# A change to a kernel

A Trainium2 kernel in Tile. Each change is traced through the code before it is run; then its result is given, and at the end why.

## The inputs

From the reference program:

~~~python
D_MODEL = 1024
BATCH = 1
SEQ = 1024
DEPTH = 1
MIX_WIDTH = D_MODEL
RWKV_WIDTH = MIX_WIDTH // 2
RWKV_HEAD_DIM = 64
RWKV_HEADS = RWKV_WIDTH // RWKV_HEAD_DIM
RWKV_DECAY_LORA = 64
RWKV_AAA_LORA = 64
RWKV_GATE_LORA = 128
RWKV_GN_EPS = 64e-5
GLA_WIDTH = MIX_WIDTH - RWKV_WIDTH
GLA_HEADS = 4
GLA_DV = GLA_WIDTH // GLA_HEADS
GLA_DK = GLA_DV // 2
GLA_KEY_WIDTH = GLA_HEADS * GLA_DK
GLA_GATE_LORA = 16
GLA_GATE_TEMP = 16.0
GLA_CHUNK = 64
CONV_WIDTH = 3
PLE_DIM = 256
D_FF = -(-8 * D_MODEL // (3 * 256)) * 256
NORM_EPS = 1e-6
RWKV_SPLITS = (RWKV_WIDTH, 2 * RWKV_WIDTH, 3 * RWKV_WIDTH,
               3 * RWKV_WIDTH + 2 * RWKV_DECAY_LORA,
               3 * RWKV_WIDTH + 2 * RWKV_DECAY_LORA + RWKV_AAA_LORA)
RWKV_IN_WIDTH = RWKV_SPLITS[-1] + RWKV_GATE_LORA
GLA_SPLITS = (2 * GLA_KEY_WIDTH + GLA_WIDTH, 2 * GLA_KEY_WIDTH + 2 * GLA_WIDTH)
GLA_IN_WIDTH = GLA_SPLITS[-1] + 2 * GLA_GATE_LORA
IN_WIDTH = RWKV_IN_WIDTH + GLA_IN_WIDTH
GRID_W = 64
def setup_inputs(seed=0):
    out = dict(first_inputs(seed))
    for name, value in second_inputs(seed + 1).items():
        if name != "x":
            out[name + "_2"] = value
    return out
def setup_inputs(seed=0):
    import zlib
    import numpy as np
    out = dict(_drawn_inputs(seed))
    spreads = {}
    factors = {'rwkv_ln_b': 5.857,
     'gla_a_up': 3.0,
     'ple_gate_b': 8.0,
     'ctx_2': 6.264,
     'c_ctx_2': 3.003,
     'b_ada_2': 3.407,
     'norm1_g_2': 8.0,
     'norm2_g_2': 22.074,
     'dw_bias_2': 36.919,
     'conv_ln_g_2': 51.803,
     'conv_ln_b_2': 47.371,
     'rpb_2': 25.1,
     'final_g_2': 21.769}
    for name, (base, spread) in spreads.items():
        noise = np.random.default_rng([zlib.crc32(name.encode()), seed]).standard_normal(out[name].shape)
        drawn = base * np.exp(spread * noise) if base else spread * noise
        out[name] = __import__('jax').numpy.asarray(drawn.astype(out[name].dtype))
    for name, factor in factors.items():
        out[name] = (out[name] * factor).astype(out[name].dtype)
    return out
~~~

## The kernel

This version passes the check below. Parts that the changes do not touch are left out, as marked.

~~~python
import math
from collections import deque
from contextlib import ExitStack
from itertools import chain
import numpy as np
import concourse.bass as bass
import concourse.tile as tile
from concourse import mybir
F32 = mybir.dt.float32
F32R = mybir.dt.float32r
I32 = mybir.dt.int32
AF = mybir.ActivationFunctionType
# ... lines 13 to 16 left out
T = 1024
D = 1024
KT = 8
# ... lines 20 to 34 left out
    off = 0
    for n, w in spec:
        VEC[n] = (off, w)
        off += w
    return off
NV = _vec_layout()
ROWS = ["ln_w", "gla_norm", "norm_mix_pre", "final_g"]
# ... lines 42 to 48 stand in the diff
        off += w
    return off
NC_ = _cst_layout()
LEVELS = (32, 16, 8, 4, 2, 1)
def host_consts():
    c = np.zeros((128, NC_), np.float32)
    def put(n, a):
        o, w = CST[n]
        c[:, o:o + w] = a
# ... lines 58 to 70 stand in the diff
    t = np.arange(64)[None]
    put("mstrict", s < t)
    put("mincf", s <= t)
    put("mincb", s + t <= 63)
    lev = np.zeros((128, 6, 64))
    for li, m in enumerate(LEVELS):
        lev[:, li] = (s // (2 * m) == t // (2 * m)) & (s // m != t // m)
    put("glev", lev.reshape(128, 384))
    return c
def host_rope():
    n = 16
    inv = (10000.0 ** (-np.arange(n, dtype=np.float32) / np.float32(n))).astype(np.float32)
    t = np.arange(T)
    rp = (t // 64).astype(np.float32)
    cp = (t % 64).astype(np.float32)
    ch = np.arange(128) % 64
    fr = inv[ch % 16]
# ... lines 88 to 94 stand in the diff
    out = np.full((H, 128, 896), np.float32(-1e30), rpb.dtype)
    qr, qc = np.meshgrid(np.arange(16), np.arange(8), indexing="ij")
    qr, qc = qr.reshape(-1), qc.reshape(-1)
    off = 0
    for j, blocks in ((3, (2, 3, 4)), (0, (0, 1)), (7, (6, 7))):
        cols = j * 8 + qc
        cs = np.clip(cols - 8, 0, 48)
        for b in blocks:
            kr, kc = qr, b * 8 + qc
            dr = kr[None] - qr[:, None]
            dc = kc[None] - cols[:, None]
            ok = ((kr[None] >= rs[qr][:, None]) & (kr[None] < rs[qr][:, None] + 8)
                  & (kc[None] >= cs[:, None]) & (kc[None] < cs[:, None] + 16))
            qi, ki = np.nonzero(ok)
# ... lines 109 to 111 left out
def host_arrays(I):
    g = {k: np.asarray(v) for k, v in I.items()}
    f = np.float32
    vec = np.zeros((128, NV), f)
    def put(n, a):
        o, w = VEC[n]
        vec[:, o:o + w] = np.asarray(a).reshape(w, 128).T
# ... lines 119 to 121 left out
    mup = np.zeros(15 * 128, f)
# ... lines 123 to 146 left out
    rows = np.zeros((len(ROWS), 1024), f)
# ... lines 148 to 153 left out
    cos, sin = host_rope()
# ... lines 155 to 165 left out
class Kern:
    def __init__(self, tc, I, out, dbg=None, stop=None):
        self.tc, self.nc, self.I, self.out = tc, tc.nc, I, out
        self.dbg = dbg or {}
        self.stop = stop
    def ld(self, out, in_):
        return self.nc.sync.dma_start(out=out, in_=in_)
    def st(self, out, in_, eng=None):
        return (eng or self.nc.sync).dma_start(out=out, in_=in_)
    def v(self, n, i=0, rows=slice(0, 128)):
        o, w = VEC[n]
        return self.vec[rows, o + i:o + i + 1]
# ... lines 178 to 185 left out
    def mm(self, out, lhsT, rhs, start=True, stop=True):
        return self.nc.tensor.matmul(out=out, lhsT=lhsT, rhs=rhs, start=start, stop=stop)
    def gemm3(self, out, pairs, first=True, last=True):
        n = 3 * len(pairs)
        i = 0
        for (lh, ll), (rh, rl) in pairs:
            for a, b in ((lh, rh), (lh, rl), (ll, rh)):
                self.mm(out, a, b, start=(first and i == 0), stop=(last and i == n - 1))
                i += 1
    def act(self, out, in_, func=AF.Copy, scale=1.0, bias=None, accum=None):
        kw = {}
        if bias is not None:
            kw["bias"] = bias
        if accum is not None:
            kw["accum_out"] = accum
        return self.nc.scalar.activation(out=out, in_=in_, func=func, scale=scale, **kw)
    def tt(self, out, a, b, op=ALU.mult, eng=None):
        return (eng or self.nc.vector).tensor_tensor(out=out, in0=a, in1=b, op=op)
    def ts(self, out, a, s1, op0=ALU.mult, s2=None, op1=None, eng=None):
        kw = dict(op1=op1) if op1 is not None else {}
        return (eng or self.nc.vector).tensor_scalar(out=out, in0=a, scalar1=s1, scalar2=s2, op0=op0, **kw)
    def stt(self, out, a, s, b, op0=ALU.mult, op1=ALU.mult):
        return self.nc.vector.scalar_tensor_tensor(out=out, in0=a, scalar=s, in1=b, op0=op0, op1=op1)
    def split(self, wh, wl, w):
        self.nc.scalar.copy(out=wh, in_=w)
        self.tt(wl, w, wh.bitcast(F32), ALU.subtract)
    def weights(self, pool, src, shape, name, bufs=None, sbufs=None):
# ... lines 213 to 219 left out
    def rstd(self, pool, ss, n, eps, name="rstd"):
# ... lines 221 to 227 left out
        self.tt(r, m, mh, ALU.pow, eng=self.nc.gpsimd)
        return r
    def dump(self, name, src):
        if name in self.dbg:
            self.st(self.dbg[name], src)
    def to_ct(self, ps, xn, t, xh, xl):
        for k0 in range(0, KT, 4):
            pt = ps.tile([128, 4, 128], F32, name="pt", tag="pt")
            for k in range(4):
                self.nc.tensor.transpose(out=pt[:, k], in_=xn[:, (k0 + k) * 128:(k0 + k + 1) * 128], identity=self.c("ident"))
            o = xh[:, k0:k0 + 4, t * 128:(t + 1) * 128]
            self.nc.scalar.copy(out=o, in_=pt)
            self.tt(xl[:, k0:k0 + 4, t * 128:(t + 1) * 128], pt, o.bitcast(F32), ALU.subtract)
    def normed(self, sp, x, w, eps=1e-6):
# ... lines 242 to 246 left out
        self.stt(xn, x, r, w)
        return xn
    def run(self):
        tc, nc = self.tc, self.nc
        with ExitStack() as es:
            const = es.enter_context(tc.tile_pool(name="const", bufs=1))
            self.const = const
# ... lines 254 to 260 stand in the diff
            nc.vector.memset(self.mhalf, -0.5)
            self.gE = const.tile([128, 2, 4, 16], F32, name="gE")
            dt = lambda shape, name: self.dr.tile(shape, F32, name=name)
            self.dO = [dt([16, 128, 4, 640], f"dO{d}") for d in range(2)]
            self.dV = [dt([T, 512], f"dV{d}") for d in range(2)]
            self.dBG = dt([T, 2, 512], "dBG")
            self.dY = dt([T, D], "dY")
            self.dH1 = dt([128, 8, T], "dH1")
            self.dH2 = dt([128, 8, T], "dH2")
            self.dH3 = dt([128, 8, T], "dH3")
            self.dcat = dt([128, 4, T], "dcat")
            self.mod = const.tile([128, 48], F32, name="mod")
            self.modc = const.tile([128, 16], F32, name="modc")
            self.dgq = dt([128, 2, T], "dgq")
            self.dgk = dt([128, 2, T], "dgk")
            self.dgv = dt([T, 512], "dgv")
            self.dgc = dt([128, 2, 2, T], "dgc")
            self.dgg = dt([T, 512], "dgg")
# ... lines 279 to 283 left out
    def z_phase(self):
        tc, nc, I = self.tc, self.nc, self.I
# ... lines 286 to 289 left out
        with ExitStack() as es:
            big = left.enter_context(tc.tile_pool(name="zbig", bufs=1, side="left"))
            ps = left.enter_context(tc.tile_pool(name="zps", bufs=3, space=PSUM, side="left"))
            xh = big.tile([128, KT, T], F32R, name="xh")
            xl = big.tile([128, KT, T], F32R, name="xl")
            wp = left.enter_context(tc.tile_pool(name="zw", bufs=1, side="left"))
            with tc.tile_pool(name="zx", bufs=3, side="right") as sp, tc.tile_pool(name="zpt", bufs=4, space=PSUM, side="right") as pt:
# ... lines 297 to 305 left out
            sp = es.enter_context(tc.tile_pool(name="zs", bufs=1, side="right"))
# ... lines 307 to 342 left out
            def shift(zp, ci, hf, out):
# ... lines 344 to 365 left out
            ident = self.c("ident")
# ... lines 367 to 379 left out
                    p = px.tile([128, 512], F32, name="pg", tag="pa", bufs=2)
# ... lines 381 to 386 left out
            mstrict = self.c("mstrict")
# ... lines 388 to 556 left out
            def front(n):
# ... lines 558 to 596 left out
                rows = lambda dram: [dram[hf * 512:(hf + 1) * 512, 256 * h + 64 * p_:256 * h + 64 * p_ + 64].rearrange("(t q) c -> q t c", q=128) for h in range(2)]
# ... lines 598 to 646 left out
    def rwkv(self, es):
# ... lines 648 to 650 left out
        sp = es.enter_context(tc.tile_pool(name="rs", bufs=2, side="right"))
# ... lines 652 to 668 left out
        def step(n, d):
            c = n if d == 0 else 15 - n
            o = ops.pop((d, n))
            zz = Z.pop((d, n))
            z, uz = zz[:, 0], zz[:, 1]
            pr = ps.tile([128, 4, 64], F32, name="rpr", tag="ru", bufs=2)
            for h in range(2):
                for p in range(4):
                    self.mm(pr[64 * h:64 * h + 64, p], o[:, p, 64 * h:64 * h + 64], z[:, 4 * h + p])
            gz = sp.tile([128, 4, 64], F32, name="gz", tag=f"gz{d}", bufs=1)
            for h in range(2):
                hp = slice(64 * h, 64 * h + 64)
                self.tt(gz[hp], z[hp, 4 * h:4 * h + 4], self.gE[hp, d, :, c].unsqueeze(2).to_broadcast([64, 4, 64]), eng=pool)
            rs = sp.tile([128, 4, 64], F32, name="rsb", tag=f"rsb{d}", bufs=1)
            nc.scalar.copy(out=rs, in_=pr)
            pu = ps.tile([128, 4, 64], F32, name="rpu", tag="ru", bufs=2)
            for h in range(2):
                for p in range(4):
                    hp = slice(64 * h, 64 * h + 64)
                    self.mm(pu[hp, p], o[:, p, 448 + 128 * h:512 + 128 * h], rs[:, p])
            for h in range(2):
                hp = slice(64 * h, 64 * h + 64)
                self.act(uz[hp, 4 * h:4 * h + 4], pu[hp], AF.Copy, scale=-1.0)
            pz = ps.tile([128, 4, 64], F32, name="rpz", tag="pz", bufs=2)
            py = ps.tile([128, 4, 64], F32, name="rpy", tag="py")
            for h in range(2):
                for p in range(4):
                    hp = slice(64 * h, 64 * h + 64)
                    self.mm(pz[hp, p], o[:, p, 128 + 192 * h:192 + 192 * h], uz[:, 4 * h + p])
            for h in range(2):
                for p in range(4):
                    ho = slice(64 - 64 * h, 128 - 64 * h)
                    self.mm(py[ho, p], o[:, p, 192 + 64 * h:256 + 64 * h], uz[:, 4 * h + p], start=True, stop=False)
                    self.mm(py[ho, p], o[:, p, 384 + 128 * h:448 + 128 * h], z[:, 4 * h + p], start=False, stop=True)
            if n < 15:
                load(d, n + 1)
                zn = Z[d, n + 1][:, 0]
                for h in range(2):
                    hp = slice(64 * h, 64 * h + 64)
                    self.tt(zn[hp, 4 * h:4 * h + 4], pz[hp], gz[hp], ALU.add)
            if c not in seen:
                nc.scalar.copy(out=Y[:, c], in_=py)
                seen.add(c)
            else:
                self.tt(Y[:, c], py, Y[:, c], ALU.add)
                finish(c)
        def finish(c):
            y = Y[:, c]
            bg = sp.tile([128, 2, 4, 64], F32, name="fbg", tag="fbg", bufs=4)
            rows = lambda dram: dram[c * 64:c * 64 + 64, 0:512].rearrange("s (p h i) -> s h p i", h=2, i=64)
# ... lines 719 to 749 left out
    def gla(self, es):
        tc, nc = self.tc, self.nc
        pool = nc.gpsimd
        sp = es.enter_context(tc.tile_pool(name="gs", bufs=1, side="left"))
        ps = es.enter_context(tc.tile_pool(name="gps", bufs=1, space=PSUM, side="left"))
        glev = sp.tile([128, 6 * 64], F32, name="glev")
        self.ld(glev, self.I["cst"][:, CST["glev"][0]:])
        glev = glev.bitcast(I32).rearrange("p (l s) -> p l s", s=64)
        nw = sp.tile([128, 128], F32, name="gnw")
        self.ld(nw, self.rowb("gla_norm", 128))
        ch = lambda ap: ap.rearrange("p (c s) -> p c s", s=64)
        for u in range(2):
# ... lines 762 to 767 left out
            V = sp.tile([128, 8, 256], F32, name="gv")
# ... lines 769 to 774 left out
            for d in range(2):
                c3 = ch(cu[:, d])
                last = c3[:, :, 63:64] if d == 0 else c3[:, :, 0:1]
# ... lines 778 to 787 left out
                        nc.tensor.transpose(out=pt[:, i], in_=kf[:, t * 128:(t + 1) * 128], identity=self.c("ident"))
# ... lines 789 to 813 left out
            for li, m in enumerate(LEVELS):
# ... lines 815 to 817 left out
                K, Q = kq[:, 0], kq[:, 1]
                for d in range(2):
                    c4 = bv(cu[:, d])
                    qs, ks = (1, 0) if d == 0 else (0, 1)
# ... lines 822 to 828 left out
                mask = glev[:, li].unsqueeze(1).to_broadcast([128, 8, 64])
# ... lines 830 to 837 left out
            for g in range(4):
# ... lines 839 to 846 left out
                for h in range(2):
                    hp = slice(64 * h, 64 * h + 64)
                    pi = ps.tile([128, 2, 128], F32, name="gpi", tag="gp", bufs=3)
                    for e in range(2):
                        for cc in range(2):
                            c = 2 * (2 * g + e) + cc
                            dd = [d for d in range(2) if (c > 0, c < 15)[d]]
                            for d in dd:
                                self.mm(pi[64 * cc:64 * cc + 64, e], qe[hp, d, c * 64:c * 64 + 64], S[hp, d, c], start=(d == dd[0]), stop=(d == dd[-1]))
# ... lines 856 to 859 left out
                nc.vector.tensor_reduce(out=ss, in_=sq.rearrange("p a b c -> p (a b) c"), axis=AX.X, op=ALU.add)
                rr = self.rstd(sp, ss, 128, 1e-6, "g")
                gt = sp.tile([128, 2, 2, 128], F32, name="ggt", tag="ggt")
                rows = lambda dram, o_: dram[g * 256:(g + 1) * 256, o_ + u * 256:o_ + u * 256 + 256].rearrange("(e q) c -> q e c", q=128)
                fl = lambda a: a.rearrange("p e h c -> p e (h c)")
                f4 = lambda a: a.rearrange("p e h c -> p (e h) c")
                self.ld(fl(gt), rows(self.dgg, 0))
                self.tt(f4(gt), f4(gt), nw.unsqueeze(1).to_broadcast([128, 4, 128]), eng=pool)
                self.tt(f4(o), f4(o), rr.unsqueeze(2).to_broadcast([128, 4, 128]))
                self.tt(o, o, gt)
                self.st(rows(self.dY, 512), fl(o))
                if "y_gla" in self.dbg:
                    self.st(rows(self.dbg["y_gla"], 0), fl(o))
    def wload(self, src):
        s, h, l = self.pg.get(), self.pg.get(True), self.pg.get(True)
        self.ld(s.f.rearrange("p (k f) -> p k f", f=src.shape[-1]), src)
        self.split(h.r, l.r, s.f)
        self.pg.put(s)
        return h, l
    def wcol(self, w, c0):
        return self.wload(w[:, c0:c0 + 128].rearrange("(k p) f -> p k f", p=128))
    def wrow(self, w, r0):
# ... lines 882 to 893 stand in the diff
        while live:
            live = False
            for it, n in ((a, na), (b, nb)):
                for _ in range(n):
                    if next(it, self) is not self:
                        live = True
    def sumsq(self, src, n=KT):
        s = [None, None]
        for k in range(n):
            q, i = self.pg.half(), k % 2
            self.act(q.f, src(k), AF.Square)
            if s[i] is None:
# ... lines 906 to 913 left out
    def rbank(self, s, n, eps):
        b = self.bk.popleft()
        ones = self.c("ones")
        for g in range(2):
            for t in range(4):
                for i in range(2):
                    t0 = t * 128 + 64 * g
                    self.mm(b[64 * g:64 * g + 64, 2 * t:2 * t + 2], s[i].f[:, t0:t0 + 64], ones[:, 0:2], start=(i == 0), stop=(i == 1))
        self.pg.drop(*s)
        r = self.rstd(self.sm, b[:, 0:8:2], n, eps)
        self.bk.append(b)
        e = self.pg.half()
        self.nc.vector.tensor_copy(out=e.f.rearrange("p (t j) -> p t j", j=128), in_=r.unsqueeze(2).to_broadcast([128, 4, 128]))
        b = self.bk.popleft()
        for t in range(4):
            ts_ = slice(t * 128, (t + 1) * 128)
            self.nc.tensor.transpose(out=b[:, ts_], in_=e.f[:, ts_], identity=self.c("ident"))
        self.pg.drop(e)
        return b
    def norm_post(self, acc, hs, w, resid):
        s = self.sumsq(lambda k: acc[k].f[:, hs])
        yield
        R = self.rbank(s, D, 1e-6)
        yield
        for k in range(KT):
            r, free, eng = resid(k)
            t = self.pg.half()
            self.stt(t.f, acc[k].f[:, hs], self.v(w, k), R)
            if eng is None:
                self.tt(acc[k].f[:, hs], t.f, r, ALU.add)
            else:
                self.padd(acc[k].f[:, hs], t.f, r)
            self.pg.drop(t)
# ... lines 947 to 953 stand in the diff
        yield
        for k in range(KT):
            t = self.pg.half()
            self.stt(t.f, acc[k].f[:, hs], scale[:, k:k + 1], R)
# ... lines 958 to 965 stand in the diff
    def mlp(self, before, x, w1s, w2, nf, head, activate, evac, side, half_done):
        H = [slice(0, 512), slice(512, 1024)]
        W, hid, D2, done = {}, {}, {}, {}
        def up(f, h):
            if f not in W:
                W[f] = [self.wcol(w, f * 128) for w in w1s]
                hid[f] = (self.pg.get(True), self.pg.get(True))
            bs = []
            for w in W[f]:
                b = self.bk.popleft()
                self.dot(b, w, x, H[h])
                bs.append(b)
            a = self.pg.half()
            activate(a, bs)
            self.bk.extend(bs)
            self.parts(hid[f], H[h], a.f)
            self.pg.drop(a)
            done[f] = done.get(f, 0) + 1
            if done[f] == 2:
                for w in W.pop(f):
                    self.pg.put(*w)
                for _ in range(2):
                    next(side, None)
        def down(g, h):
# ... lines 990 to 993 left out
            for ch in range(KT):
                b = self.bk.popleft()
                self.gemm3(b, [((D2[f][0].r[:, ch * 128:(ch + 1) * 128], D2[f][1].r[:, ch * 128:(ch + 1) * 128]),
                                (hid[f][0].r[:, H[h]], hid[f][1].r[:, H[h]])) for f in fs])
                evac(ch, H[h], b, g == 0)
                self.bk.append(b)
                yield
# ... lines 1001 to 1032 left out
        for _ in down(g, 0):
# ... lines 1034 to 1041 left out
    def ada(self):
        nc, I = self.nc, self.I
# ... lines 1044 to 1049 left out
        for cb in range(12):
# ... lines 1051 to 1064 left out
            for _, m, a in todo:
                b = self.bk.popleft()
                for g in range(2):
                    for j in range(4):
                        self.mm(b[64 * g:64 * g + 64, 2 * j:2 * j + 2], a.f[:, j * 128 + 64 * g:j * 128 + 64 * g + 64], ones[:, 0:2])
                self.tt(m[:, 4 * cb:4 * cb + 4], b[:, 0:8:2], self.vec[:, bo + 4 * cb:bo + 4 * cb + 4], ALU.add)
                self.bk.append(b)
                self.pg.drop(a)
            yield
    def context(self):
        nc, I = self.nc, self.I
        ident = self.c("ident")
        sC = self.sm.tile([128, 8], F32, name="sC", bufs=1)
        self.stt(sC, self.modc[:, 8:16], 1.0, self.vs("norm1_g"), ALU.add, ALU.mult)
        ch, cl = [self.pg.get(True) for _ in range(2)], [self.pg.get(True) for _ in range(2)]
        for t in range(2):
            x, q = self.pg.get(), self.pg.get()
            self.ld(x.f, I["ctx"][t * 128:(t + 1) * 128])
            ss = self.sm.tile([128, 1], F32, name="css")
            self.act(q.f, x.f, AF.Square, accum=ss)
            self.pg.put(q)
            self.ts(x.f, x.f, self.rstd(self.sm, ss, D, 1e-6), ALU.mult)
            for g in range(2):
                b = self.bk.popleft()
                for k in range(4):
                    nc.tensor.transpose(out=b[:, k * 128:(k + 1) * 128], in_=x.f[:, (4 * g + k) * 128:(4 * g + k + 1) * 128], identity=ident)
# ... lines 1091 to 1093 left out
                self.bk.append(b)
                v = lambda a: a.rearrange("p (k t) -> p k t", t=256)[:, :, t * 128:(t + 1) * 128]
                m3 = m.f.rearrange("p (k t) -> p k t", t=128)
                nc.scalar.copy(out=v(ch[g].r), in_=m3)
                self.tt(v(cl[g].r), m3, v(ch[g].f), ALU.subtract)
                self.pg.drop(m)
            self.pg.put(x)
# ... lines 1101 to 1124 stand in the diff
    def dumph(self, name, x, hs):
        if name in self.dbg:
            for k in range(len(x)):
                self.st(self.dbg[name][:, k, hs], x[k].f[:, hs])
    def back_phase(self):
        tc, nc, I = self.tc, self.nc, self.I
        pool = nc.gpsimd
        H = [slice(0, 512), slice(512, 1024)]
        ident = self.c("ident")
        parts, banks = [], []
        for st, side, n, nb in ((self.right, "right", 27, 5), (self.left, "left", 16, 3)):
            st.close()
            m = st.enter_context(tc.tile_pool(name="mem" + side, bufs=1, side=side))
            parts.append((m, n))
            if side == "right":
                self.sm = st.enter_context(tc.tile_pool(name="sm", bufs=4, side=side))
            b = st.enter_context(tc.tile_pool(name="bank" + side, bufs=1, space=PSUM, side=side))
            banks += [b.tile([128, 512], F32, name=f"{side}{i}") for i in range(nb)]
        self.pg = Pages(parts, 12)
        self.bk = deque(banks)
        pg, bk = self.pg, self.bk
        x = [(pg.get(True), pg.get(True)) for _ in range(KT)]
        acc = [pg.get() for _ in range(KT)]
        rest = self.out_proj(x, acc)
        sides = self.ada()
        def silu_mul(a, bs):
            self.act(a.f, bs[0], AF.Silu)
            self.tt(a.f, a.f, bs[1])
        def add(ch, hs, b, first):
            if first:
                nc.scalar.copy(out=acc[ch].f[:, hs], in_=b)
            else:
                self.tt(acc[ch].f[:, hs], b, acc[ch].f[:, hs], ALU.add)
        def ffn_done(h):
            hs = H[h]
# ... lines 1160 to 1173 left out
        for _ in sides:
# ... lines 1175 to 1177 left out
        acc = self.acc
# ... lines 1179 to 1185 left out
        def last(h):
            for t in range(4 * h, 4 * h + 4):
                ts_ = slice(t * 128, (t + 1) * 128)
                ss = self.sm.tile([128, 2], F32, name="fss")
                bs = []
# ... lines 1191 to 1209 left out
        for _ in rest:
            pass
    def out_proj(self, x, acc):
        nc, I, pg, bk = self.nc, self.I, self.pg, self.bk
        ident = self.c("ident")
        H = [slice(0, 512), slice(512, 1024)]
# ... lines 1216 to 1228 left out
        W = {}
# ... lines 1230 to 1264 left out
    def ple(self, before, x):
        nc, I, pg, bk = self.nc, self.I, self.pg, self.bk
        H = [slice(0, 512), slice(512, 1024)]
        pT = [self.wload(I["pT"][k * 128:(k + 1) * 128].unsqueeze(1)) for k in range(2)]
        pw = [self.wload(I["ple_proj"][k * 128:(k + 1) * 128].unsqueeze(1)) for k in range(2)]
        ge, W = [], {}
        def embed():
            for ch in range(KT):
                ge.append(pg.get())
                cs = slice(ch * 128, (ch + 1) * 128)
                for hs in H:
# ... lines 1276 to 1278 left out
                    bk.append(b)
                    yield
        def gate(c0, c1, h):
            for ch in range(c0, c1):
                if h == 0:
                    W[ch] = self.wcol(I["ple_gate"], ch * 128)
                b, g = bk.popleft(), pg.half()
                self.dot(b, W[ch], x, H[h])
                self.act(g.f, b, AF.Sigmoid, bias=self.v("ple_gate_b", ch))
                self.tt(ge[ch].f[:, H[h]], ge[ch].f[:, H[h]], g.f)
                bk.append(b)
                pg.drop(g)
                if h == 1:
                    pg.put(*W.pop(ch))
                yield
        def norm(h):
            hs = H[h]
            if h == 0:
                self.sA = self.sm.tile([128, 8], F32, name="sA", bufs=1)
                self.stt(self.sA, self.mod[:, 8:16], 1.0, self.vs("norm1_g"), ALU.add, ALU.mult)
            g = [e.f[:, hs] for e in ge]
            s = self.sumsq(lambda k: g[k])
            yield
            R = self.rbank(s, D, 1e-6)
            yield
            for k in range(KT):
                r = pg.half()
                self.ld(r.f, self.dH2[:, k, hs])
                self.stt(g[k], g[k], self.v("norm_ple", k), R)
                if k % 2:
                    self.padd(g[k], g[k], r.f)
                else:
                    self.tt(g[k], g[k], r.f, ALU.add)
                pg.drop(r)
                self.st(self.dH3[:, k, hs], g[k])
# ... lines 1314 to 1320 stand in the diff
        self.weave(before, embed(), 2, 1)
        for a in (*pT, *pw):
            pg.put(*a)
        for a in (gate(0, 2, 0), gate(0, 2, 1), gate(2, 8, 0)):
            for _ in a:
                pass
        self.weave(norm(0), chain(gate(2, 8, 1), self.context()), 5, 1)
        return norm(1)
    def attention(self, before, x):
        nc, I, pg, bk = self.nc, self.I, self.pg, self.bk
# ... lines 1331 to 1340 stand in the diff
                for i in range(i0, i0 + n):
                    if h == 0:
# ... lines 1343 to 1352 stand in the diff
                            pg.put(*w)
                    yield
        def conv(i, eng):
            dwk = self.vs("dwk")
            cv[i] = pg.get()
            self.ts(cv[i].f, glu[i].f, dwk[:, 60 + i:61 + i], ALU.mult, self.v("dwb", i), ALU.add)
            yield
            for j in range(31):
                if j == 15:
                    continue
                lo, hi = max(0, 15 - j), min(T, T + 15 - j)
                o, g, k = cv[i].f[:, lo:hi], glu[i].f[:, lo + j - 15:hi + j - 15], dwk[:, 4 * j + i:4 * j + i + 1]
                if eng is None:
                    self.stt(o, g, k, o, ALU.mult, ALU.add)
                else:
                    t = pg.get()
                    self.act(t.f[:, lo:hi], g, AF.Copy, scale=k)
                    self.tt(o, o, t.f[:, lo:hi], ALU.add, eng=eng)
                    pg.put(t)
                yield
            pg.put(glu.pop(i))
        def convs(ids, eng):
            for i in ids:
                for _ in conv(i, eng):
                    yield
        cgs = [convs((0, 2, 3), None), convs((1,), pool)]
        def step(n):
            for _ in range(n):
                next(cgs[0], None)
                if n != 1:
                    next(cgs[1], None)
        def proj(c0):
            w = self.wcol(I["w_in2"], c0)
# ... lines 1386 to 1392 stand in the diff
            yield None, None, o
# ... lines 1394 to 1436 stand in the diff
            qs = slice(j * 128, (j + 1) * 128)
            sw, sc = [bk.popleft() for _ in range(2)], [bk.popleft() for _ in range(2)]
            for h in range(2):
                self.mm(sw[h][:, :nk], qr.f[hp[h], qs], kr.f[hp[h], kb[0] * 128:kb[0] * 128 + nk])
            for h in range(2):
                self.mm(sc[h][:, :256], q.f[hp[h], qs], self.kc.f[hp[h], p * 256:(p + 1) * 256])
            Pw, Pc = [pg.half() for _ in range(2)], pg.half()
            for h in range(2):
                mx = self.sm.tile([128, 1], F32, name="mx")
                nc.vector.tensor_reduce(out=mx, in_=sc[h][:, :256], axis=AX.X, op=ALU.max)
                m2 = self.sm.tile([128, 1], F32, name="m2")
                w, c = Pw[h].f[:, :nk], Pc.f[:, h * 256:(h + 1) * 256]
                nc.vector.tensor_tensor_reduce(out=w, in0=sw[h][:, :nk], in1=bias[h].f[:, bo:bo + nk], scale=1.0, scalar=mx, op0=ALU.add, op1=ALU.max, accum_out=m2)
                self.ts(m2, m2, -1.0)
                l = self.sm.tile([128, 2], F32, name="l")
                self.act(w, w, AF.Exp, bias=m2, accum=l[:, 0:1])
                self.act(c, sc[h][:, :256], AF.Exp, bias=m2, accum=l[:, 1:2])
                r = self.sm.tile([128, 1], F32, name="lr")
# ... lines 1455 to 1459 left out
            return p, j, kb, Pw, Pc
        def turn(st):
            p, j, kb, Pw, Pc = st
            blocks = [Pw[h].f[:, i * 128:(i + 1) * 128] for i in range(len(kb)) for h in range(2)]
            blocks += [Pc.f[:, h * 256 + i * 128:h * 256 + (i + 1) * 128] for i in range(2) for h in range(2)]
            PT = []
            for g in range(0, len(blocks), 4):
                n = min(4, len(blocks) - g)
                b = bk.popleft()
                for i in range(n):
                    nc.tensor.transpose(out=b[:, i * 128:(i + 1) * 128], in_=blocks[g + i], identity=ident)
                t = pg.half()
                nc.scalar.copy(out=t.f[:, :n * 128], in_=b[:, :n * 128])
                bk.append(b)
                PT.append(t)
            pg.drop(*Pw, Pc)
# ... lines 1476 to 1488 stand in the diff
            bk.append(b)
        first = u_tiles(0, 3)
        def head():
            for _ in range(3):
# ... lines 1493 to 1500 stand in the diff
        for _ in first:
# ... lines 1502 to 1512 stand in the diff
            oT[p] = pg.get()
            for j in range(8):
                stages.append(soft(p, j, bias))
                next(nxt, None)
                step(2)
                if len(stages) > 1:
                    weigh(turn(stages.pop(0)))
                    step(1)
            for _ in nxt:
                pass
# ... lines 1523 to 1529 stand in the diff
            self.ld(o.f, self.dcat[:, p])
            if "att" in self.dbg:
                self.st(self.dbg["att"][:, p], o.f)
            for hs in H:
                self.parts(x[p], hs, o.f[:, hs])
            pg.put(o)
        o512 = self.sm.tile([128, 128], F32, name="o512", bufs=1)
        self.ts(o512, self.c("ones"), 1.0 / 512)
        for hs in H:
            b = bk.popleft()
            for i in range(4):
                self.mm(b, o512, cv[i].f[:, hs], start=(i == 0), stop=(i == 3))
            for i in range(4):
                self.tt(cv[i].f[:, hs], cv[i].f[:, hs], b, ALU.subtract)
            bk.append(b)
            R = self.rbank(self.sumsq(lambda k: cv[k].f[:, hs], 4), 512, 1e-6)
            for i in range(4):
                self.tt(cv[i].f[:, hs], cv[i].f[:, hs], R)
                self.act(cv[i].f[:, hs], cv[i].f[:, hs], AF.Silu, scale=self.v("clng", i), bias=self.v("clnb", i))
                self.parts(x[4 + i], hs, cv[i].f[:, hs])
            bk.append(R)
            self.dumph("cv", [cv[i] for i in range(4)], hs)
        pg.put(*[cv[i] for i in range(4)])
        self.acc = acc = [pg.get() for _ in range(KT)]
        sA2 = self.sm.tile([128, 8], F32, name="sA2", bufs=1)
        self.stt(sA2, self.mod[:, 32:40], 1.0, self.vs("norm2_g"), ALU.add, ALU.mult)
        W = {}
        def gemm(c0, c1, h):
            for ch in range(c0, c1):
                if h == 0:
                    W[ch] = self.wcol(I["w_out2"], ch * 128)
                r = pg.half()
                self.ld(r.f, self.dH3[:, ch, H[h]])
                b = bk.popleft()
# ... lines 1564 to 1586 left out
class Pages:
# ... lines 1588 to 1590 left out
        self.free, self.hfree = deque(range(len(self.pools))), deque(range(nh))
# ... lines 1592 to 1594 left out
    def get(self, r=False):
        slot = self.free.popleft()
        return self.new(self.pools[slot], slot, 1024, r, "page")
    def put(self, *bs):
        self.free.extend(b.slot for b in bs)
# ... lines 1600 to 1608 left out
    I = {n[3:]: nc.dram_tensor(n, a.shape, mybir.dt.from_np(a.dtype), kind="ExternalInput").ap() for n, a in arrays.items()}
# ... lines 1610 to 1614 left out
~~~

## The check

Each version is built for the chip and then run in the instruction-level simulator with its race detector on. The run must end, and the outputs must be finite and agree with the reference within bounds. A version can fail by a data race, a semaphore race, a deadlock, NaN or inf, wrong values, a read of memory that it has not written, or a refusal by the build. The simulator fills memory that was never written with NaN and refuses most reads of bytes that still belong to an earlier tile. Tile gives a tile its slot at its first write; tiles of one tag take their slots in the order in which the code first writes them, while other ready work may be reordered; a deadlock over slots is found when the kernel is built. The race detector takes semaphore waits and drains, with what follows from them, as order. Queue order serves between TensorE's matmuls and transposes, except in the row-tile case below; on another engine it does not order a compute instruction's write after an earlier compute instruction's read, whatever the distance. It also counts as data races, when nothing orders them, two engines on one PSUM bank and 32-partition quadrant, reads included; two matmuls from different row tiles of one tiling mode into one bank and quadrant; and two Pool instructions in which different Q7 cores both read or both write the same 16 partitions, the cores being counted from each operand's start partition. A wait on an engine's compute instruction covers its earlier compute instructions. Most reads of SBUF or PSUM bytes last written under another tensor's name are refused, padding included.

## Change 1, to the kernel above

~~~diff
--- before.py
+++ after.py
@@ -42,7 +42,7 @@
 CST = {}
 def _cst_layout():
     spec = [("ident", 128), ("bones", 128), ("ones", 128), ("ind", 2),
-            ("mstrict", 64), ("mincf", 64), ("mincb", 64), ("perm", 128), ("glev", 6 * 64)]
+            ("mstrict", 64), ("mincf", 64), ("mincb", 64), ("glev", 6 * 64)]
     off = 0
     for n, w in spec:
         CST[n] = (off, w)
@@ -58,13 +58,6 @@
     i = np.arange(128)
     put("ident", np.eye(128))
     put("bones", (i[:, None] // 64 == i[None] // 64))
-    perm = np.zeros((128, 128))
-    for m in range(128):
-        if m % 32 < 16:
-            perm[m, m + 16] = -1.0
-        else:
-            perm[m, m - 16] = 1.0
-    put("perm", perm.T)
     put("ones", 1.0)
     put("ind", (i[:, None] // 64 == np.arange(2)[None]))
     s = (i % 64)[:, None]
@@ -88,7 +81,7 @@
     pos = np.where((ch < 32)[:, None], rp[None], cp[None])
     ang = (pos * fr[:, None]).astype(np.float32)
     blk = lambda a: np.ascontiguousarray(a.astype(np.float32).reshape(128, 16, 8, 8).transpose(0, 2, 1, 3)).reshape(128, T)
-    return blk(np.cos(ang)), blk(np.sin(ang))
+    return blk(np.cos(ang)), blk(np.sin(ang) * np.where(ch % 32 < 16, -1.0, 1.0)[:, None])
 def host_bias(rpb):
     H = rpb.shape[0]
     rs = np.clip(np.arange(16) - 4, 0, 8)
@@ -254,7 +247,7 @@
             self.dr = es.enter_context(tc.tile_pool(name="dr", bufs=1, space=DRAM))
             self.vec = const.tile([128, NV], F32, name="vec")
             self.ld(self.vec, self.I["vec"])
-            nc_ = CST["perm"][0]
+            nc_ = CST["glev"][0]
             self.cst = const.tile([128, nc_], F32, name="cst")
             self.ld(self.cst, self.I["cst"][:, :nc_])
             self.mhalf = const.tile([128, 1], F32, name="mhalf")
@@ -882,12 +875,19 @@
         return self.wload(w[r0:r0 + 128].unsqueeze(1))
     def dot(self, out, w, x, hs, ks=range(KT), first=True, last=True):
         ks = list(ks)
-        self.gemm3(out, [((w[0].r[:, k * 128:(k + 1) * 128], w[1].r[:, k * 128:(k + 1) * 128]), (x[k][0].r[:, hs], x[k][1].r[:, hs])) for k in ks], first, last)
+        at = hs if callable(hs) else lambda a: a[:, hs]
+        self.gemm3(out, [((w[0].r[:, k * 128:(k + 1) * 128], w[1].r[:, k * 128:(k + 1) * 128]), (at(x[k][0].r), at(x[k][1].r))) for k in ks], first, last)
     def parts(self, o, hs, src, src2=None):
         self.nc.scalar.copy(out=o[0].r[:, hs], in_=src)
         self.tt(o[1].r[:, hs], src, o[0].f[:, hs], ALU.subtract)
     def padd(self, out, a, b):
         return self.tt(out, a, b, ALU.add, eng=self.nc.gpsimd)
+    @staticmethod
+    def blk(a, h):
+        return a.rearrange("p (b r c) -> p b r c", b=8, c=8)[:, :, 8 * h:8 * h + 8]
+    @staticmethod
+    def nat(a):
+        return a.rearrange("p (r b c) -> p b r c", b=8, c=8)
     def weave(self, a, b, na=2, nb=1):
         a, b = iter(a), iter(b)
         live = True
@@ -947,7 +947,8 @@
             free()
             yield
         self.bk.append(R)
-    def norm_pre(self, x, acc, hs, scale, shift=None):
+    def norm_pre(self, x, acc, hs, scale, shift=None, view=None, order=lambda a: a):
+        view = view or (lambda a: a[:, hs])
         s = self.sumsq(lambda k: acc[k].f[:, hs])
         yield
         R = self.rbank(s, D, 1e-6)
@@ -958,8 +959,8 @@
             if shift is None:
                 self.parts(x[k], hs, t.f)
             else:
-                self.act(x[k][0].r[:, hs], t.f, AF.Identity, bias=shift[:, k:k + 1])
-                self.stt(x[k][1].r[:, hs], t.f, shift[:, k:k + 1], x[k][0].f[:, hs], ALU.add, ALU.subtract)
+                self.act(view(x[k][0].r), order(t.f), AF.Identity, bias=shift[:, k:k + 1])
+                self.stt(view(x[k][1].r), order(t.f), shift[:, k:k + 1], view(x[k][0].f), ALU.add, ALU.subtract)
             self.pg.drop(t)
             yield
         self.bk.append(R)
@@ -1101,24 +1102,29 @@
             yield
         self.kc, self.vc = self.pg.get(), self.pg.get()
         col = lambda a, k: a[k // 4].r[:, (k % 4) * 256:(k % 4 + 1) * 256]
-        for i in range(8):
-            w = self.wcol(I["w_in2"], 512 + 128 * i)
-            b = self.bk.popleft()
-            ks = lambda a, k: a.r[:, k * 128:(k + 1) * 128]
-            self.gemm3(b[:, 0:256], [((ks(w[0], k), ks(w[1], k)), (col(ch, k), col(cl, k))) for k in range(KT)])
-            self.pg.put(*w)
-            if i < 4:
-                nc.scalar.copy(out=self.kc.f[:, i * 256:(i + 1) * 256], in_=b[:, 0:256])
-                self.bk.append(b)
-            else:
+        for c in range(2):
+            bs = [self.bk.popleft() for _ in range(2)]
+            for g in range(4):
+                w = self.wload(I["w_in2"][g * 256:(g + 1) * 256, 512 + 512 * c:1024 + 512 * c].rearrange("(k p) f -> p k f", p=128))
+                wk = lambda k: [a.r[:, k * 512:(k + 1) * 512] for a in w]
+                for t in range(2):
+                    ts_ = slice(t * 128, (t + 1) * 128)
+                    self.gemm3(bs[t], [((col(ch, 2 * g + k)[:, ts_], col(cl, 2 * g + k)[:, ts_]), wk(k)) for k in range(2)], g == 0, g == 3)
+                self.pg.put(*w)
+                yield
+            for t in range(2):
+                if c:
+                    nc.scalar.copy(out=self.vc.f[:, t * 512:(t + 1) * 512], in_=bs[t])
+                    self.bk.append(bs[t])
+                    continue
                 v = self.pg.half()
-                nc.scalar.copy(out=v.f[:, 0:256], in_=b[:, 0:256])
-                self.bk.append(b)
+                nc.scalar.copy(out=v.f, in_=bs[t])
+                self.bk.append(bs[t])
                 b = self.bk.popleft()
-                for t in range(2):
-                    nc.tensor.transpose(out=b[:, t * 128:(t + 1) * 128], in_=v.f[:, t * 128:(t + 1) * 128], identity=ident)
+                for i in range(4):
+                    nc.tensor.transpose(out=b[:, i * 128:(i + 1) * 128], in_=v.f[:, i * 128:(i + 1) * 128], identity=ident)
                 self.pg.drop(v)
-                nc.scalar.copy(out=self.vc.f.rearrange("p (t c) -> p t c", c=512)[:, :, (i - 4) * 128:(i - 3) * 128], in_=b[:, 0:256].rearrange("p (t c) -> p t c", c=128))
+                nc.scalar.copy(out=self.kc.f.rearrange("p (i t) -> p i t", t=256)[:, :, t * 128:(t + 1) * 128], in_=b.rearrange("p (i t) -> p i t", t=128))
                 self.bk.append(b)
             yield
         self.pg.put(*ch, *cl)
@@ -1314,7 +1320,7 @@
                 yield
             bk.append(R)
             self.dumph("h3", ge, hs)
-            for _ in self.norm_pre(x, ge, hs, self.sA, self.mod[:, 0:8]):
+            for _ in self.norm_pre(x, ge, hs, self.sA, self.mod[:, 0:8], lambda a: self.blk(a, h), self.nat):
                 yield
             if h:
                 pg.put(*ge)
@@ -1331,10 +1337,10 @@
         pool = nc.gpsimd
         ident = self.c("ident")
         H = [slice(0, 512), slice(512, 1024)]
-        glu, cv, oT, Q = {}, {}, {}, {}
-        def blk(a, h):
-            return a.rearrange("p (b r c) -> p r b c", b=8, c=8)[:, 8 * h:8 * h + 8]
-        nat = lambda a: a.rearrange("p (r b c) -> p r b c", b=8, c=8)
+        glu, cv, oT, Q, V = {}, {}, {}, {}, []
+        blk, nat = self.blk, self.nat
+        X = [lambda a, h=h: a.rearrange("p (b s) -> p b s", s=128)[:, :, 64 * h:64 * h + 64] for h in range(2)]
+        rows = lambda a: a.rearrange("p (b s) -> p b s", s=64)
         def u_tiles(i0, n):
             W = {}
             for h in range(2):
@@ -1343,10 +1349,12 @@
                         W[i] = [self.wcol(I["w_in2"], c0 + i * 128) for c0 in (2048, 1536)]
                         glu[i] = pg.get()
                     b, a = bk.popleft(), bk.popleft()
-                    self.dot(b, W[i][0], x, H[h])
-                    self.dot(a, W[i][1], x, H[h])
-                    self.act(glu[i].f[:, H[h]], b, AF.Sigmoid)
-                    self.tt(glu[i].f[:, H[h]], glu[i].f[:, H[h]], a)
+                    self.dot(rows(b), W[i][0], x, X[h])
+                    self.dot(rows(a), W[i][1], x, X[h])
+                    g = nat(glu[i].f[:, H[h]])
+                    v = lambda a: a.rearrange("p (b r c) -> p b r c", b=8, c=8)
+                    self.act(g, v(b), AF.Sigmoid)
+                    self.tt(g, g, v(a))
                     bk.extend((a, b))
                     if h == 1:
                         for w in W[i]:
@@ -1386,7 +1394,7 @@
             o = pg.get()
             for h in range(2):
                 b = bk.popleft()
-                self.dot(b, w, x, H[h])
+                self.dot(rows(b), w, x, X[h])
                 yield h, b, o
                 bk.append(b)
             pg.put(*w)
@@ -1394,43 +1402,43 @@
         def rope(src):
             dst = pg.get()
             for hs in H:
-                b = bk.popleft()
-                self.mm(b, perm, src.f[:, hs])
                 t = pg.half()
-                self.tt(t.f, b, sin.f[:, hs])
-                bk.append(b)
+                nc.vector.stream_shuffle(out=t.f, in_=src.f[:, hs], mask=[(i + 16) % 32 for i in range(32)])
+                self.tt(t.f, t.f, sin.f[:, hs], eng=pool)
                 self.tt(dst.f[:, hs], src.f[:, hs], cos.f[:, hs], eng=pool)
                 self.tt(dst.f[:, hs], dst.f[:, hs], t.f, ALU.add)
                 pg.drop(t)
             return dst
-        def qkv(p):
+        def values():
+            w = [self.wload(I["w_in2"][g * 256:(g + 1) * 256, 1024:1536].rearrange("(k p) f -> p k f", p=128)) for g in range(4)]
+            for j in range(8):
+                if j % 2 == 0:
+                    V.append(pg.get())
+                b = bk.popleft()
+                xb = lambda a: a.r[:, j * 128:(j + 1) * 128]
+                wk = lambda k: [a.r[:, k % 2 * 512:k % 2 * 512 + 512] for a in w[k // 2]]
+                self.gemm3(b, [((xb(x[k][0]), xb(x[k][1])), wk(k)) for k in range(KT)])
+                nc.scalar.copy(out=V[j // 2].f[:, H[j % 2]], in_=b)
+                bk.append(b)
+                yield
+            for a in w:
+                pg.put(*a)
+        def qk(p):
             for h, b, kx in proj(512 + p * 128):
                 if h is not None:
-                    nc.scalar.copy(out=blk(kx.f, h), in_=nat(b))
+                    nc.scalar.copy(out=X[h](kx.f), in_=rows(b))
                     yield
             kr = rope(kx)
             pg.put(kx)
             for h, b, qx in proj(p * 128):
                 if h is not None:
-                    self.act(blk(qx.f, h), nat(b), AF.Copy, scale=0.125)
+                    self.act(X[h](qx.f), rows(b), AF.Copy, scale=0.125)
                     yield
             qr = rope(qx)
-            for h, b, vx in proj(1024 + p * 128):
-                if h is not None:
-                    nc.scalar.copy(out=blk(vx.f, h), in_=nat(b))
-                    yield
-            v = pg.get()
-            for g in range(2):
-                b = bk.popleft()
-                for j in range(4):
-                    nc.tensor.transpose(out=b[:, j * 128:(j + 1) * 128], in_=vx.f[:, (4 * g + j) * 128:(4 * g + j + 1) * 128], identity=ident)
-                nc.scalar.copy(out=v.f[:, H[g]], in_=b)
-                bk.append(b)
-            pg.put(vx)
-            Q[p] = (qx, qr, kr, v)
+            Q[p] = (qx, qr, kr)
         hp = [slice(0, 64), slice(64, 128)]
         def soft(p, j, bias):
-            q, qr, kr, _ = Q[p]
+            q, qr, kr = Q[p]
             kb = [b for b in (j - 1, j, j + 1) if 0 <= b < 8]
             bo = 384 if j == 0 else 640 if j == 7 else 0
             nk = 128 * len(kb)
@@ -1476,13 +1484,12 @@
             return p, j, kb, PT
         def weigh(st):
             p, j, kb, PT = st
-            v = Q[p][3]
             b = bk.popleft()
             n = len(kb) + 2
             for i in range(n):
                 for h in range(2):
                     m = 2 * i + h
-                    vv = v.f[:, kb[i] * 128 + 64 * h:kb[i] * 128 + 64 * h + 64] if i < len(kb) else self.vc.f[:, (i - len(kb)) * 512 + p * 128 + 64 * h:(i - len(kb)) * 512 + p * 128 + 64 * h + 64]
+                    vv = V[kb[i] // 2].f[:, kb[i] % 2 * 512 + p * 128 + 64 * h:kb[i] % 2 * 512 + p * 128 + 64 * h + 64] if i < len(kb) else self.vc.f[:, (i - len(kb)) * 512 + p * 128 + 64 * h:(i - len(kb)) * 512 + p * 128 + 64 * h + 64]
                     self.mm(b[hp[h], 0:128], vv, PT[m // 4].f[:, (m % 4) * 128:(m % 4 + 1) * 128], start=(i == 0), stop=(i == n - 1))
             pg.drop(*PT)
             nc.vector.tensor_copy(out=oT[p].f.rearrange("p (r b c) -> p b r c", b=8, c=8)[:, j], in_=b[:, 0:128].rearrange("p (r c) -> p r c", c=8))
@@ -1493,8 +1500,6 @@
                 next(first)
                 yield
         self.weave(before, head(), 6, 1)
-        perm = self.sm.tile([128, 128], F32, name="perm", bufs=1)
-        self.ld(perm, I["cst"][:, CST["perm"][0]:CST["perm"][0] + 128])
         cos, sin = pg.get(), pg.get()
         self.ld(cos.f, I["cos"])
         self.ld(sin.f, I["sin"])
@@ -1502,11 +1507,13 @@
             pass
         for _ in u_tiles(3, 1):
             step(2)
-        for _ in qkv(0):
+        for _ in values():
+            step(2)
+        for _ in qk(0):
             step(2)
         stages = []
         for p in range(4):
-            nxt = qkv(p + 1) if p < 3 else iter(())
+            nxt = qk(p + 1) if p < 3 else iter(())
             bias = [pg.get() for _ in range(2)]
             for h in range(2):
                 self.ld(bias[h].f[:, :896], I["bias"][2 * p + h])
@@ -1523,7 +1530,7 @@
             weigh(turn(stages.pop(0)))
             self.st(self.dcat[:, p], oT[p].f)
             pg.put(*bias, *Q.pop(p), oT.pop(p))
-        pg.put(cos, sin, self.kc, self.vc)
+        pg.put(cos, sin, self.kc, self.vc, *V)
         step(96)
         for p in range(4):
             o = pg.get()
~~~

### Trace

**Step 1. The diff, hunk by hunk.**
- Constants: `perm` leaves `CST`; `sin` gains a sign for `ch % 32 < 16`; the resident `cst` load ends at `glev`.
- `dot` accepts a callable view. `blk` and `nat` become static, with order `p b r c`.
- `norm_pre` gains `view` and `order`, so x may be written through another pattern.
- `context`: two 512-column passes, weights of `[128, 2, 512]`, banks `bs`, pages `kc`, `vc`.
- `ple.norm`: passes `lambda a: self.blk(a, h)` and `self.nat`, so x is stored in block order.
- `u_tiles`, `proj`: read x through `X[h]`, write banks through `rows`.
- `rope`: `stream_shuffle` replaces the matmul with `perm`.
- `values` fills four pages `V`; `qk` makes three pages; `weigh` reads `V`; the final put adds `*V`.

**Step 2. Constants.** Is any user of `perm` left? `rope` no longer names it and its load is removed. `glev` is still last, so `CST["glev"][0]:` gives 384 columns. Sign: the old row m had -1 at m+16 for m % 32 < 16, so out[m] = -src[m+16]. The new path takes src[(m+16) % 32] within each 32-partition quadrant and multiplies by -sin there, +sin elsewhere. The products are equal. The shuffle goes SBUF to SBUF on VectorE, and the page titled VectorE: DVE Perf Modes in the Trainium skill lists `STREAM_SHUFFLE` for fp32 at 1×. The multiply on Pool then touches only SBUF (`t.f`, `sin.f`). Both hold.

**Step 3. The view arithmetic.** A 1024-column page as `(b r c)` with b = 8, c = 8 has r = 16, so column = 128b + 8r + c. `blk(a, h)` takes r in 8h..8h+7, shape 8×8×8. `nat(t.f)` on 512 columns is `(r b c)`, column 64r + 8b + c, permuted to b r c, also 8×8×8. For h = 0, b = 0 the written columns are 0–63; for b = 4 they are 512–575; for b = 7 they are 896–959. So half 0 now occupies columns in both halves of the page. `X[h]` slices `64h:64h+64` of every 128, the same set. Readers in `attention` agree with the writer.

**Step 4. Who reads x while `norm(0)` writes it?** The old write was `x[k][0].r[:, hs]`, columns 0–511 for h = 0. The caller is:
`self.weave(norm(0), chain(gate(2, 8, 1), self.context()), 5, 1)`.
`gate(2, 8, 1)` does `self.dot(b, W[ch], x, H[h])` with H[1] = 512–1023, on the same list `x` that `norm` hands to `norm_pre`. `dot` gets a slice there, so it reads columns 512–1023 plainly, which should still hold the earlier phase's x for tokens 512–1023. Does any gate call come after the first new write?

Steps of `norm(0)`: 1 sumsq, 2 `rbank`, 3–10 the eight k, 11 the sumsq inside `norm_pre`, 12 its `rbank`, 13–20 the writes of x[0]..x[7].
- Round 1: norm steps 1–5, then gate ch = 2. x untouched.
- Round 2: steps 6–10, then ch = 3. x untouched.
- Round 3: steps 11–15 write x[0], x[1], x[2] through `blk(., 0)`, columns 512–575, 640–703, 768–831, 896–959 among them. Then ch = 4 reads x[0..7] at 512–1023.
- Round 4: steps 16–20 write x[3]..x[7]; then ch = 5.
- Rounds 5 and 6: ch = 6 and 7.

For ch = 4 three of eight K tiles are replaced in 256 of the 512 columns; for ch = 5, 6, 7 all eight are. The replaced columns hold the modulated norm of h3 for tokens 0–511.

**Step 5. Could something restore order?** Tile derives dependencies from the order in which the code issues accesses. A read issued after a write waits for it, so it gets the new data; no race arises, only the wrong operand. `gate` indexes `x` itself, not a copy. The other gates, `gate(0, 2, 0)`, `gate(0, 2, 1)` and `gate(2, 8, 0)`, finish before the weave. Only `gate(2, 8, 1)` is exposed, and the diff does not alter it.

**Step 6. Does it reach the output?** `self.act(g.f, b, AF.Sigmoid, ...)` then multiplies `ge[ch].f[:, H[1]]` for ch 4–7. `norm(1)` squares all eight `ge` tiles, so the wrong gates also shift R for the affected tokens, and `dH3` carries them into the residual. The values stay finite. The bias factor of 8 on `ple_gate_b` could saturate some gates; its base draw is not printed, but saturation across whole tiles is not indicated.

**Step 7. `norm(1)` against `attention`.** `head` runs the first three `u_tiles` trips at h = 0, reading columns 128b..128b+63, while `norm(1)` writes 128b+64..128b+127. They are disjoint, and h = 1 trips follow the weave.

**Step 8. `context`.** Weights: s.f viewed as 2×512 fills the page's 1024 columns. `bs[t]` accumulates with start at g = 0 only and stop at g = 3, one group per bank. Keys: the transposes put i-th 128 channels at i*128, copied to `i*256 + t*128`, which is what `soft` reads at `p * 256`. Values land at `t*512 + channel`, matching `weigh`. Two banks plus one transpose bank fit the eight.

**Step 9. Pages.** There are 27 + 16 = 43 if each listed count is a page count; the `Pages` body is left out. At `values`: x 16, `kc`/`vc` 2, `cos`/`sin` 2, glu 4, cv 2, weights 8, `V` 4, one conv temporary: 39. In the p loop: 16 + 2 + 2 + 4 + 6 + `Q` 3 + bias 2 + `oT` 1 = 36, plus about four for `qk`: 40. No exhaustion. `V[kb // 2]` column `kb % 2 * 512 + p * 128 + 64h` matches how `values` stores block j.

**Step 10. Weighing.** Nothing met earlier shows a refusal, a stall or an unwritten read. The three-free-dim patterns in `norm_pre`'s `stt` are the remaining build doubt, since the Trainium skill does not say whether that instruction takes them. The certain fault is step 4: on every schedule the gates for ch 4–7, second half, use overwritten x. The forecast is finite but wrong outputs.

Verdict before the run: it gives wrong values (chance of passing: 4 in 100).

### Result

The version was refused by the build.

~~~text
AssertionError: scalar_tensor_tensor: in0 lowers to [[512, 128], [8, 8], [64, 8], [1, 8]], which has 3 free dimensions of more than one element; the compiler back end takes at most two besides the partition dimension (contiguous dimensions merge: slice or rearrange the operand so that they do, or issue one scalar_tensor_tensor per outer index) (the compiler back end: "ScalarTensorTensor instruction requires 2D or 3D inputs")
  line 898, in weave: if next(it, self) is not self:
  line 1323, in norm: for _ in self.norm_pre(x, ge, hs, self.sA, self.mod[:, 0:8], lambda a: self.blk(a, h), self.nat):
  line 963, in norm_pre: self.stt(view(x[k][1].r), order(t.f), shift[:, k:k + 1], view(x[k][0].f), ALU.add, ALU.subtract)
  line 201, in stt: return self.nc.vector.scalar_tensor_tensor(out=out, in0=a, scalar=s, in1=b, op0=op0, op1=op1)
~~~

## Trying a fix

Step 10 left this as a doubt only. In `norm_pre`, `order(t.f)` is `nat`, so column 64r + 8b + c is walked as b, r, c: steps 8, 64, 1 with counts of 8, the message's `[8, 8], [64, 8], [1, 8]`. No two of these merge, and `scalar_tensor_tensor` takes two free dimensions. The change's `order` and `view` set it off; the `act` before it was accepted. The repair must add `shift` on the contiguous `t.f` and leave only the subtraction, a `tensor_tensor`, on the block patterns, which keeps x in block order. The refusal hid step 4's fault: `gate(2, 8, 1)` reads old x after `norm(0)` has begun its writes at its step 13. All six gate trips must be issued before that.

~~~diff
--- before.py
+++ after.py
@@ -960,6 +960,7 @@
                 self.parts(x[k], hs, t.f)
             else:
-                self.act(view(x[k][0].r), order(t.f), AF.Identity, bias=shift[:, k:k + 1])
-                self.stt(view(x[k][1].r), order(t.f), shift[:, k:k + 1], view(x[k][0].f), ALU.add, ALU.subtract)
+                self.ts(t.f, t.f, shift[:, k:k + 1], ALU.add)
+                self.nc.scalar.copy(out=view(x[k][0].r), in_=order(t.f))
+                self.tt(view(x[k][1].r), order(t.f), view(x[k][0].f), ALU.subtract)
             self.pg.drop(t)
             yield
@@ -1331,5 +1332,5 @@
             for _ in a:
                 pass
-        self.weave(norm(0), chain(gate(2, 8, 1), self.context()), 5, 1)
+        self.weave(norm(0), chain(gate(2, 8, 1), self.context()), 2, 1)
         return norm(1)
     def attention(self, before, x):
~~~

The addition is contiguous and no `scalar_tensor_tensor` sees a block pattern. At two norm steps per gate trip, round 6 issues norm steps 11 and 12 and then ch = 7; the first write of x is step 13, in round 7. No page or bank is added. The risk is that `tensor_tensor` must take three free dimensions, here and in `u_tiles`; the Trainium skill's page on DVE scalar operands gives it three 3-D patterns. A pass is likely. Chance of passing: 80 in 100.

The patched version passed the check.

The run confirms that the build takes the three operations and the three-free-dimension `tensor_tensor`, and that the outputs agree; the patched version was not run on a chip. The patch cures both faults for the check and keeps block order. The `weave` hunk was not tested alone. "leave only the subtraction" is inexact: the `scalar.copy` also uses block patterns. Of `order` and `view`, only `order` set off the refusal. The repair need not take this form either, since the message also offers one `scalar_tensor_tensor` per outer index. It gives up the 5 to 1 interleave and rests on counted yields.

## Why change 1 failed

The build's limit is two free dimensions besides the partition dimension for `scalar_tensor_tensor`, counted after contiguous ones merge. The `blk` operands keep to it, because r and c merge into 64 contiguous elements; the `nat` input does not. Before the change `x[k][1].r[:, hs]` and `t.f` were each one contiguous run.

The second rule: an access gets what was written before it in program order, and Tile's waits keep that order, right or wrong. Before the change the store for h = 0 stayed in columns 0–511, away from the gate's `H[1]`, so the interleave of `weave` did not matter. Once `blk` spreads the store over both halves, the gates have to come first.

On a chip. The build refuses this version, so no program exists and nothing reaches a chip.

The trace in hindsight. Step 10 went wrong. It named "the three-free-dim patterns in `norm_pre`'s `stt`" and left them as a "remaining build doubt", ranking wrong values first, though a refusal at build precedes any value. Step 3 had the shapes, calling both sides 8×8×8, but did not reduce them by merging contiguous dimensions. Step 10's plural is also too wide, as the message faults `in0` alone.

Step 4's fault stands by the code. No run showed it alone, since the build refused the version first.

To carry over. When a change feeds a permuted view to `scalar_tensor_tensor`, write out each operand's steps and counts, merge contiguous dimensions, and count what is left against the limit of two free dimensions. When a store is reordered across a page, check every reader that relied on halves being disjoint.
